# A change to a kernel

A Trainium2 kernel in raw Bass. Each change is traced through the code before it is run; then its result is given, and at the end why.

## The inputs

From the reference program:

~~~python
D_MODEL = 1024
BATCH = 1
SEQ = 512
DEPTH = 1
DEC_BATCH = 8
DEC_SEQ = 1
PAST_LEN = 4096
PAGE_SIZE = 128
PLE_DIM = 256
N_HEADS = 16
QK_NOPE = 64
QK_ROPE = 32
V_HEAD = 64
Q_LORA = 384
KV_LORA = 256
ROPE_THETA = 10000.0
ATTN_SCALE = (QK_NOPE + QK_ROPE) ** -0.5
Q_BLOCK = 128
C_CONV = 512
CONV_WIDTH = 31
CONV_STATE = CONV_WIDTH - 1
N_GROUPS = 4
EXPERTS_PER_GROUP = 8
N_EXPERTS = N_GROUPS * EXPERTS_PER_GROUP
TOP_K = 2
D_EXPERT = 256
MOE_BLOCK = 128
DN_ALPHA = (2 * DEPTH) ** 0.25
DN_BETA = (8 * DEPTH) ** -0.25
LN_EPS = 1e-5
RMS_EPS = 1e-6
NEG_INF = -1e30
OFF_KV = Q_LORA
OFF_KR = OFF_KV + KV_LORA
OFF_CONV = OFF_KR + QK_ROPE
OFF_GA = OFF_CONV + 2 * C_CONV
OFF_GB = OFF_GA + D_MODEL
D_IN = OFF_GB + D_MODEL
IN_OFFSETS = (OFF_KV, OFF_KR, OFF_CONV, OFF_GA, OFF_GB)
kernel_name = "hybrid_conv_mla_hiermoe_deepnorm_step"
~~~

The reference program's inputs, by name, type and shape:

~~~text
x_prompt: float32 [1, 512, 1024]
x_sample: float32 [8, 1, 1024]
cache_ckv: float32 [1, 320, 128, 256]
cache_krope: float32 [1, 320, 128, 32]
state_conv: float32 [1, 8, 30, 512]
page_table: int32 [8, 32]
p_prompt: float32 [1, 1, 512, 256]
p_sample: float32 [1, 8, 1, 256]
w_in: float32 [1, 1024, 3744]
q_norm_g: float32 [1, 384]
w_uq: float32 [1, 384, 1536]
kv_norm_g: float32 [1, 256]
w_uk: float32 [1, 256, 16, 64]
w_uv: float32 [1, 256, 16, 64]
w_o_attn: float32 [1, 1024, 1024]
w_dw: float32 [1, 31, 512]
b_dw: float32 [1, 512]
conv_ln_g: float32 [1, 512]
conv_ln_b: float32 [1, 512]
w_pw2: float32 [1, 512, 1024]
w_out: float32 [1, 1024, 1024]
ln1_g: float32 [1, 1024]
ln1_b: float32 [1, 1024]
w_group: float32 [1, 1024, 4]
w_router: float32 [1, 1024, 32]
w_gate: float32 [1, 32, 1024, 256]
w_up: float32 [1, 32, 1024, 256]
w_down: float32 [1, 32, 256, 1024]
ln2_g: float32 [1, 1024]
ln2_b: float32 [1, 1024]
w_ple_gate: float32 [1, 1024, 1024]
w_ple_proj: float32 [1, 256, 1024]
ple_norm_g: float32 [1, 1024]
~~~

## The kernel

This version passes the check below. Parts that the changes do not touch are left out, as marked.

~~~python
from contextlib import ExitStack
import numpy as np
import concourse.bass as bass
from concourse import mybir
F32 = mybir.dt.float32
I32 = mybir.dt.int32
U32 = mybir.dt.uint32
ALU = mybir.AluOpType
ACT = mybir.ActivationFunctionType
AX = mybir.AxisListType
P = 128
D = 1024
NPR = 512
NS = 8
T = NPR + NS
TH = T // 2
KD = D // P
# ... lines 18 to 24 left out
NA = KKV + 1 + KQ + 2 * KC
# ... lines 26 to 33 left out
NEXP, NGRP, EPG, DE = 32, 4, 8, 256
CAP = 64
EPAIRS = NEXP // 2
LOAD_ORDER = [0, 1, 2, 5, 6, 3, 7, 8, 9, 4, 10, 11, 12, 13, 14, 15]
SECOND = {3: EPAIRS, 4: EPAIRS + 1}
PASS = [(b, k) for k, w in enumerate(LOAD_ORDER) for b in (w, SECOND.get(w)) if b is not None]
NPASS = len(PASS)
LAST_USE = {k: i for i, (b, k) in enumerate(PASS)}
OVB = 2 * T // CAP
# ... lines 43 to 47 left out
EW = EW1 + 2 * D
TILES = 5
ROWS = [P, P, P, P, NS]
ORDER = [4, 0, 1, 2, 3]
ORDER2 = [0, 4, 1, 2, 3]
A_ORDER = [B_CQ, B_CQ + 1, B_CQ + 2] + [B_CA + c for c in range(2 * KC)] + [B_CKV, B_CKV + 1, B_KR]
UNITS = ([("a", b) for b in A_ORDER] + [("ks", 0)] + [("gb", j) for j in range(8)] + [("ga", j) for j in range(6)]
# ... lines 55 to 57 left out
def weights_of(i):
    kind, j = UNITS[i]
# ... lines 60 to 67 left out
def matmuls_of(q):
    kind, h = UNITS[q // 2][0], q % 2
# ... lines 70 to 72 left out
def place_behind(done):
    return min([q for q in range(2 * NU) if DONE[q] >= done], default=LAST)
K_AT = [place_behind(DONE[FIRST] + n * (DONE[LAST] - 2 * GAP - DONE[FIRST]) // (STEPS - 1)) for n in range(STEPS)]
T_AT = [place_behind(DONE[q] + GAP) for q in K_AT]
V_AT = [place_behind(DONE[q] + GAP) for q in T_AT[:-1]]
# ... lines 78 to 84 stand in the diff
R_EXP, R_EXP2, R_RANK, R_IDX, R_IDS, R_STEPS = 12, 17, 21, 46, 50, 61
HF_STEPS = 8
SCALE = float((NOPE + ROPE) ** -0.5)
ALPHA = float(2.0 ** 0.25)
LN_EPS, RMS_EPS = 1e-5, 1e-6
# ... lines 90 to 93 left out
CGID = CTHR + 8
CEID = CGID + 32
# ... lines 96 to 105 left out
VQG, VKG, VBD, VLG, VLB, VDW = 0, 3, 5, 9, 13, 17
NVEC = VDW + KC * CW
A_MIX = 0
A_OT = 4160
A_XT = 8320
A_HT = 12480
A_SIGB = A_HT + B_CA * T
A_EXT = A_HT + NA * T
# ... lines 114 to 149 left out
A_WBIG = A_EXT
# ... lines 151 to 155 left out
A_W0 = A_X1T + 1024
A_W1 = A_OT
A_W2 = A_WBIG
assert A_W2 + 2 * EW == A_X1
A_XG = A_MIX
A_XGT = A_XG + 2048
A_HS = A_XGT + 1024
A_HTS = A_HS + 512
assert A_HTS + 256 <= A_OT
A_Y = A_W1 + 2 * EW
A_PLT = A_Y + 2048
# ... lines 167 to 184 stand in the diff
    with ctx:
        def sb(name, shape, dt=F32):
            return ctx.enter_context(nc.sbuf_tensor(name, shape, dt))
        def sem(name):
            return ctx.enter_context(nc.semaphore(name))
        arena = sb("arena", [P, ARENA])
        ps = ctx.enter_context(nc.psum_tensor("ps", [P, 8, 512], F32))
        def at(off, n):
            return arena[:, off:off + n]
# ... lines 194 to 200 stand in the diff
        hTh = at(A_HT, NA * T).rearrange("p (b h t) -> p b h t", b=NA, h=2)
        w1 = at(A_W1R, 4 * KD * P).rearrange("p (s k m) -> p s k m", s=4, k=KD)
        ext = at(A_EXT, KC * (CW - 1 + NPR)).rearrange("p (c t) -> p c t", c=KC)
        exs = at(A_EXS, KC * NS * CW).rearrange("p (c b w) -> p c b w", c=KC, b=NS)
# ... lines 205 to 264 left out
        mv = sb("mv", [P, 2])
        rstd = sb("rstd", [P, 2])
# ... lines 267 to 275 left out
        gv, gi, ev, ei = by_tile(8), by_tile(8, U32), by_tile(8), by_tile(8, U32)
# ... lines 277 to 283 left out
        two, upto, before, place, far, near, shift = (route(32) for _ in range(7))
# ... lines 285 to 292 left out
        gates = sb("gates", [P, 2, TILES])
        slotu = sb("slotu", [P, 2, TILES], U32)
        ovf = sb("ovf", [1, 17])
        ovi = sb("ovi", [1, 17], I32)
        ovc = at(A_X1T, 512).rearrange("p (b e) -> p b e", b=16)[0:1]
        plc = at(A_X1T, 1024).rearrange("p (b e) -> p b e", b=32)[0:1]
# ... lines 299 to 305 stand in the diff
        sgE = at(A_HS, 256)
        hs = at(A_HS + 256, 256)
        htT = at(A_HTS, 256).rearrange("p (c n) -> p c n", c=2)
        yb = at(A_Y, 2 * D).rearrange("p (s n) -> p s n", s=2)
        ln2r = at(A_ROWS, 2 * D).rearrange("p (t n) -> p t n", t=2)
# ... lines 311 to 317 stand in the diff
        sqf = at(A_SQF, D)
        nparts = at(A_NP, D)
        pz = at(A_PZ, D)
# ... lines 321 to 326 stand in the diff
        s_wq = sem("s_wq")
        s_ini = sem("s_ini")
# ... lines 329 to 402 left out
        s_x1 = [sem(f"s_x1{t}") for t in range(TILES)]
        s_r = sem("s_r")
# ... lines 405 to 409 left out
        s_wx = [sem(f"s_w{q}") for q in range(3)]
# ... lines 411 to 432 stand in the diff
        s_hs = sem("s_hs")
        s_hb = sem("s_hb")
        s_pzd = sem("s_pzd")
        s_fy = sem("s_fy")
        s_yo = [sem("s_yoa"), sem("s_yob")]
        s_own = sem("s_own")
# ... lines 439 to 445 stand in the diff
                self.h = sem(n + "h")
                self.sg = sem(n + "sg")
# ... lines 448 to 451 left out
                self.ya = sem(n + "ya")
                self.yd = sem(n + "yd")
# ... lines 454 to 457 left out
        def narrow(bank, rows32, w):
            for k0 in (0, 4):
                for h in range(2):
                    for j in range(4):
                        y = nc.tensor.matmul(ps[32 * j:32 * j + 32, bank + h, :], rows32(k0 + j),
                                             w[:, k0 + j, h * 512:(h + 1) * 512], start=(k0 == 0), stop=(k0 == 4))
            return y
        def narrow_sum(bank, part, which):
            for h in range(2):
                y = nc.tensor.matmul(ps[0:NS, bank + h, :], con[:, CSUM + NS * which:CSUM + NS * (which + 1)],
# ... lines 468 to 477 stand in the diff
            for q in range(4):
                sp.dma_start(xT[:, 2 * q:2 * q + 2], a["xT"][:, 2 * q:2 * q + 2]).then_inc(s_x[q], 16)
            sp.dma_start(con[:], a["con"]).then_inc(s_con, 16)
# ... lines 481 to 499 left out
            for n in range(2, STEPS):
                if n == 8:
                    sp.wait_ge(s_gl, 2 * KC)
                    sp.dma_start(o["conv_p"], ext[:, :, NPR:NPR + CW - 1]).then_inc(s_out, 16)
# ... lines 504 to 538 left out
            sp.dma_start(lnr[:], a["lnrows"][:, 0:2]).then_inc(s_wb, 16)
            def expert_weights(s, x, e, down):
                lo, hi, done = (EW1, EW, s_wd) if down else (0, EW1, s_wx)
                e = slice(e, e + 1) if isinstance(e, int) else bass.ds(e, 1)
                sp.dma_start(wx[s][:, x, lo:hi], a["wexp"][e, :, lo:hi].rearrange("a p n -> (a p) n")
                             ).then_inc(done[s], 16)
# ... lines 545 to 548 left out
            sp.dma_start(wpp[:], a["w_plp"]).then_inc(s_plw, 16)
            sp.dma_start(plT[:], a["plT"]).then_inc(s_plw, 16)
# ... lines 551 to 553 left out
            def store_x1(u):
                t = ORDER[u]
                sp.wait_ge(s_fd, FD * (u + 1))
                sp.dma_start(x1d[t * P:t * P + ROWS[t]], x1[0:ROWS[t], t]).then_inc(s_x1[u], 16)
# ... lines 558 to 562 left out
            store_x1(TILES - 1)
# ... lines 564 to 570 stand in the diff
                sp.load(n, ids[0:1, 2 * LOAD_ORDER[k]:2 * LOAD_ORDER[k] + 2])
                sp.wait_ge(m.h, LAST_USE[k - 3] + 1)
                for x in range(2):
                    expert_weights(k % 3, x, sp.snap(n[x], min_val=0, max_val=NEXP - 1), 0)
            def down_weights(k):
                n = numbers[2 * (k % 3):2 * (k % 3) + 2]
                sp.wait_ge(m.y, LAST_USE[k - 3] + 1)
# ... lines 578 to 580 left out
            for k in range(3, EPAIRS):
                early = k + 1 < EPAIRS and LAST_USE[k - 2] == LAST_USE[k - 3] + 1
                if early:
                    gate_up_weights(k + 1)
# ... lines 585 to 600 stand in the diff
                sp.sem_inc(s_own, 1)
                for x in range(2):
                    e = sp.value_load(ovi[0:1, bass.ds(2 * (p - NPASS) + x, 1)], min_val=0, max_val=NEXP - 1)
# ... lines 604 to 616 stand in the diff
            sp.wait_ge(s_yo[0], 48)
# ... lines 618 to 620 left out
        def _(pe):
            mm = nc.tensor.matmul
# ... lines 623 to 628 left out
            def unit(i, half):
                kind, j = UNITS[i]
# ... lines 631 to 1051 left out
            def down(p, slot, loaded):
                pe.wait_ge(m.he, p + 1)
                if not (isinstance(p, int) and p == 0):
                    pe.wait_ge(m.ya, p)
                    pe.wait_ge(m.yd, p)
                pe.wait_ge(s_wd[slot], loaded)
                for c in range(2):
                    for h in range(2):
                        for x in range(2):
                            o0 = EW1 + c * D + h * 512
                            y = mm(ps[64 * x:64 * x + 64, 6 + h, :], htT[:, c, 64 * x:64 * x + 64],
                                   wx[slot][:, x, o0:o0 + 512], start=(c == 0), stop=(c == 1))
                y.then_inc(m.y, 1)
            pe.wait_ge(s_r, R_IDX)
# ... lines 1066 to 1071 stand in the diff
                if p + 1 < NPASS:
                    rows_in(p + 1, (p + 1) % 2, 16 * ((p + 1) // 2 + 1))
                if p > 0:
                    slot, n = weight_slot(PASS[p - 1][1])
                    down(p - 1, slot, 32 * n)
# ... lines 1077 to 1092 stand in the diff
                pe.wait_ge(s_hf, HF_STEPS * (u + 1))
                if u >= 1:
                    pe.wait_ge(s_hc, 2 * u)
# ... lines 1096 to 1128 stand in the diff
                            y = mm(ps[:, b + h, :], fbT[:, u % 2, k], plg[:, k, h * 512:(h + 1) * 512],
                                   start=(k == 0), stop=(k == KD - 1))
                        y.then_inc(s_h, 1)
        @block.scalar
        def _(act):
# ... lines 1134 to 1136 left out
            def soft_step(n):
                g = n % 8
                act.wait_ge(s_st, 2 * n + 2)
                if g > 0:
                    av(decay[:, n:n + 1], negm[:, n - 1:n], ACT.Exp, bias=negm[:, n:n + 1], scale=-1.0).then_inc(s_dc, 1)
# ... lines 1142 to 1147 left out
            for i in range(NU):
                kind, j = UNITS[i]
                pair = ps[:, 2 * (i % 2):2 * (i % 2) + 2, 0:TH]
                if 2 * i == QSUMS:
                    act.wait_ge(s_ss, 1)
                    av(tmph[:, 2], ps[:, 4:6, 0:TH], ACT.Sqrt, bias=eps[:, 0:1], scale=1.0 / QL).then_inc(s_rt, 1)
# ... lines 1154 to 1206 left out
                if (kind, j) == ("cs", 1):
                    for c in range(KC):
                        act.wait_ge(s_ln, 6 + c)
                        av(aT[:, c], aT[:, c], ACT.Silu, bias=vec[:, VLB + c:VLB + c + 1],
                           scale=vec[:, VLG + c:VLG + c + 1]).then_inc(s_sqc, 1)
            def out_n(p):
                act.wait_ge(s_gn, p + 1)
                for x in range(2):
                    av(qT[0:64, p % 4, x], ps[64 * x:64 * x + 64, 0, :], ACT.Copy).then_inc(s_nout, 1)
            def out_k(p, s):
                act.wait_ge(s_gk, p + 1)
                for x in range(2):
                    av(kT[0:64, s, x], ps[64 * x:64 * x + 64, 1, :], ACT.Copy).then_inc(s_kout, 1)
            def soft(p, x):
                hh = 2 * p + x
                for n, i in enumerate((0, 2, 1, 3)):
# ... lines 1223 to 1226 left out
                    av(q, q, ACT.Exp, bias=nb[:, x, i:i + 1], scale=SCALE, accum_out=rs[:, x, i:i + 1]).then_inc(s_ex, 1)
            def out_p(p, x):
# ... lines 1229 to 1231 left out
                for n, (bank, i) in enumerate(((7, 1), (6, 3))):
                    act.wait_ge(s_tp, 3 * hh + n + 2)
                    av(pT[:, x, 0:i + 1, i * P:(i + 1) * P], ps[:, bank, 0:(i + 1) * P].rearrange("p (j q) -> p j q", q=P),
                       ACT.Copy).then_inc(s_ta, 1)
            def out_o(p):
                act.wait_ge(s_o, p + 1)
                av(oT[:, p, 0:NPR], ps[:, 7, :], ACT.Copy).then_inc(s_ot, 1)
            out_n(0)
# ... lines 1240 to 1245 stand in the diff
                    out_p(p - 1, 1)
                soft(p, 0)
                if p + 1 < PAIRS and p % 2 == 0:
                    out_n(p + 1)
                if p == 0:
                    act.wait_ge(s_os, 1)
                    av(oT[:, :, NPR:T], ps[:, 5, 0:PAIRS * NS].rearrange("p (k b) -> p k b", k=PAIRS),
                       ACT.Copy).then_inc(s_ose, 1)
# ... lines 1254 to 1271 left out
            for u, t in enumerate(ORDER):
# ... lines 1273 to 1276 left out
                av(rstd[0:n, 0:1], mv[0:n, 1:2], ACT.Sqrt, bias=eps[0:n, 1:2]).then_inc(s_fa, 1)
            def ple_out(u):
                t, b = ORDER[u], 2 - 2 * (u % 2)
                n = ROWS[t]
                act.wait_ge(s_pp, u + 1)
                act.wait_ge(s_fx, u + 1)
                act.wait_ge(s_x1[u], 16)
                av(x1[0:n, t], ps[0:n, b:b + 2, :].rearrange("p h n -> p (h n)"), ACT.Copy).then_inc(s_ppe, 1)
            x1_out(TILES - 1)
            ple_out(0)
            act.wait_ge(s_r, R_EXP)
            av(gg[:], gx[:], ACT.Exp).then_inc(s_ra, 1)
            act.wait_ge(s_r, R_EXP2)
# ... lines 1290 to 1292 left out
            def rows_in(p):
                act.wait_ge(m.xt, p + 1)
                av(xgT[:, 0:4], ps[:, 0, :].rearrange("p (k n) -> p k n", k=4), ACT.Copy).then_inc(m.xa, 1)
            def gate(p):
                act.wait_ge(m.h, p + 1)
                av(sgE, ps[:, 2, 0:DE], ACT.Silu).then_inc(m.sg, 1)
            def rows_out(p, s, stored):
# ... lines 1300 to 1306 stand in the diff
                if p + 1 < NPASS:
                    rows_in(p + 1)
# ... lines 1309 to 1329 stand in the diff
                for h in range(2):
                    av(fbT[:, u % 2, 4 * h:4 * h + 4, 0:n], ps[:, 4 + h, :].rearrange("p (k n) -> p k n", k=4)[:, :, 0:n],
                       ACT.Copy).then_inc(s_hc, 1)
            def sigmoid(u):
                n, b = ROWS[ORDER2[u]], 2 * (u % 2)
                act.wait_ge(s_h, u + 1)
                if u >= 2:
                    act.wait_ge(s_pzd, u - 1)
                    act.wait_ge(s_hs, 2 * (u - 1))
                av(sg[0:n, u % 2], ps[0:n, b:b + 2, :].rearrange("p h n -> p (h n)"), ACT.Sigmoid).then_inc(s_hg, 1)
            def squares(u):
                n = ROWS[ORDER2[u]]
                act.wait_ge(s_pm, u + 1)
                av(sqf[0:n], sg[0:n, u % 2], ACT.Square, accum_out=rms[0:n, 0:1]).then_inc(s_hs, 1)
# ... lines 1344 to 1352 stand in the diff
            turned(1)
# ... lines 1354 to 1367 left out
            for h in range(2):
                act.wait_ge(s_h, TILES + h)
                av(sg[:, 0, 512 * h:512 * (h + 1)], ps[:, h, :], ACT.Sigmoid).then_inc(s_hg, 1)
                if h == 1:
                    av(rms[:, 5:6], eps[:, 0:1], ACT.Sqrt)
                act.wait_ge(s_pm, TILES + h)
# ... lines 1374 to 1376 left out
            av(rms[:, 1:2], rms[:, 0:1], ACT.Sqrt, bias=eps[:, 0:1], scale=1.0 / D).then_inc(s_hs, 1)
        @block.vector
        def _(dve):
# ... lines 1380 to 1385 stand in the diff
            v.memset(qn, 0.0).then_inc(s_ini, 1)
            v.memset(fin[:], 0.0).then_inc(s_ini, 1)
            dve.wait_ge(s_ini, N_INI)
# ... lines 1389 to 1395 left out
            def conv_s():
                e3 = exw.rearrange("p (b w) -> p b w", b=NS)
                for c in range(KC):
# ... lines 1399 to 1402 left out
                    v.tensor_reduce(aT[:, c, NPR:T], e3, AX.X, ALU.add).then_inc(s_sc, 1)
                    dve.wait_ge(s_sc, 3 * c + 2)
                    v.tensor_scalar(aT[:, c, NPR:T], aT[:, c, NPR:T], vec[:, VBD + c:VBD + c + 1], None,
                                    ALU.add).then_inc(s_sc, 1)
# ... lines 1407 to 1440 left out
            def summed(n):
                r = n // 8
                dve.wait_ge(s_vs, n + 1)
                if n % 8 == 0:
                    v.tensor_copy(osum[:, r], ps[:, 7, 0:KVL]).then_inc(s_oa, 1)
                else:
                    dve.wait_ge(s_dc, n - n // 8)
                    dve.wait_ge(s_oa, n)
                    v.scalar_tensor_tensor(out=osum[:, r], in0=osum[:, r], scalar=decay[:, n:n + 1],
                                           in1=ps[:, 7, 0:KVL], op0=ALU.mult, op1=ALU.add).then_inc(s_oa, 1)
# ... lines 1451 to 1462 left out
            for i in range(NU):
                kind, j = UNITS[i]
# ... lines 1465 to 1569 left out
            def scale(p, x):
# ... lines 1571 to 1704 left out
            def step(ins):
                ins.then_inc(s_r, 1)
                count[0] += 1
                dve.wait_ge(s_r, count[0])
# ... lines 1709 to 1805 left out
            step(v.tensor_copy(ovi[:], ovf[:]))
            dve.wait_ge(s_ra, 1)
            step(v.tensor_reduce(gv[:, :, 0], gg, AX.X, ALU.add))
            step(v.reciprocal(gv[:, :, 1], gv[:, :, 0]))
# ... lines 1810 to 1816 stand in the diff
                dve.wait_ge(m.xt, p + 1)
                v.tensor_copy(xgT[:, 4:8], ps[:, 1, :].rearrange("p (k n) -> p k n", k=4)).then_inc(m.xd, 1)
            def hidden(p):
                dve.wait_ge(m.sg, p + 1)
# ... lines 1821 to 1824 left out
            def rows_out(p, s, stored):
# ... lines 1826 to 1832 stand in the diff
                if p + 1 < NPASS:
                    rows_in(p + 1)
# ... lines 1835 to 1859 stand in the diff
                n = ROWS[t]
# ... lines 1861 to 1870 stand in the diff
                dve.wait_ge(s_pzd, u + 1)
# ... lines 1872 to 1874 left out
                if u >= 2:
# ... lines 1876 to 1896 stand in the diff
            last(3)
            for h in range(2):
                q = sg[:, 0, 512 * h:512 * (h + 1)]
                dve.wait_ge(s_hg, TILES + h)
                v.tensor_tensor(q, q, x1[:, ORDER2[-1], 512 * h:512 * (h + 1)], ALU.mult).then_inc(s_pm, 1)
                dve.wait_ge(s_pm, TILES + h)
                dve.wait_ge(s_fy, TILES - 1)
                v.tensor_tensor(pz[:, 512 * h:512 * (h + 1)], q, pgr[:, 512 * h:512 * (h + 1)], ALU.mult).then_inc(s_pzd, 1)
            dve.wait_ge(s_hs, 2 * TILES)
            v.tensor_tensor(rms[:, 0:1], rms[:, 3:4], rms[:, 4:5], ALU.add).then_inc(s_hb, 1)
# ... lines 1907 to 1909 left out
            dve.wait_ge(s_pzd, TILES + 1)
            dve.wait_ge(s_yo[0], 32)
            v.scalar_tensor_tensor(out=yo[:, 0], in0=pz, scalar=rms[:, 2:3], in1=fx[:, ORDER2[-1]], op0=ALU.mult,
                                   op1=ALU.add).then_inc(s_fy, 1)
        @block.gpsimd
        def _(pool):
            gp = nc.gpsimd
# ... lines 1917 to 1932 left out
            for s in range(2):
# ... lines 1934 to 1941 stand in the diff
            def block_of(p):
                return PASS[p][0] if p < NPASS else p
            def gather(p):
# ... lines 1945 to 1947 left out
                gp.indirect_dma_start(xg[:, p % 2], None, x1d, bass.IndirectOffsetOnAxis(ap=idx[:, b:b + 1], axis=0),
                                     bounds_check=T - 1, oob_is_err=False).then_inc(s_xg[p % 2], 16)
            def scatter(p):
                pool.wait_ge(m.ya, p + 1)
                pool.wait_ge(m.yd, p + 1)
                b = block_of(p)
                gp.indirect_dma_start(ybd, bass.IndirectOffsetOnAxis(ap=idy[:, b:b + 1], axis=0), yb[:, p % 2], None,
# ... lines 1955 to 1984 stand in the diff
    con[:, CI:CI + P] = np.eye(P)
    con[:, C1:C1 + P] = 1.0
    con[:, CU:CU + P] = q[:, None] < q[None, :]
    con[:, CM + 384:CM + 512] = np.where(q[None, :] <= q[:, None], 0.0, NEG)
# ... lines 1989 to 2020 left out
def laid_out(i):
# ... lines 2022 to 2028 left out
    def blocks(w):
# ... lines 2030 to 2051 left out
    con, rope = constants()
# ... lines 2053 to 2058 left out
    out = {
        "xT": chunks(x.T), "x": x, "w1": w1, "wuq": wuq, "ukt": ukt, "wpair": wpair, "wrope": wrope, "wo": blocks(i["w_o_attn"][0]),
        "w_out": chunks(i["w_out"][0]),
        "w_rt": chunks(np.concatenate([i["w_group"][0], i["w_router"][0]], 1)),
        "wexp": np.concatenate([ex.reshape(NEXP, P, -1), dn.reshape(NEXP, P, -1)], -1),
        "w_plg": chunks(i["w_ple_gate"][0]), "w_plp": chunks(i["w_ple_proj"][0]), "plT": chunks(ple.T),
# ... lines 2065 to 2070 stand in the diff
def kernel(**inputs):
    import concourse.bacc as bacc
    from concourse.bass_utils import run_bass_kernel_spmd
    arrays = laid_out({n: np.asarray(v) for n, v in inputs.items()})
# ... lines 2075 to 2088 left out
~~~

## The check

Each version is built for the chip and then run in the instruction-level simulator with its race detector on. The run must end, and the outputs must be finite and agree with the reference within bounds. A version can fail by a data race, a semaphore race, a deadlock, NaN or inf, wrong values, a read of memory that it has not written, or a refusal by the build. The simulator fills memory that was never written with NaN and refuses most reads of bytes that still belong to an earlier tile.

## Change 1, to the kernel above

~~~diff
--- before.py
+++ after.py
@@ -78,7 +78,7 @@
 K_STEP, T_STEP, V_STEP = ({q: n for n, q in enumerate(places)} for places in (K_AT, T_AT, V_AT))
 assert len(K_STEP) == len(T_STEP) == STEPS and len(V_STEP) == STEPS - 1
 TAPS_AT, TAPS_END = 2 * AT["a", B_CKV], 2 * AT["cs", 0] - 2
-N_INI = 7
+N_INI = 8
 N_NRM = 4 + 5 + 3
 CONV_STEPS = KC * CW
 LN_STEPS, FD = 10, 7
@@ -167,18 +167,29 @@
 assert A_PLT + 2 * T <= A_EXT
 A_WPP = A_Y
 A_PG = A_X1T
-A_PLG = A_W1
-A_ROWS = A_W1 + 8192
-A_FX = A_W2
-A_FBT = A_FX + TILES * D
+DIRECT = 2
+NVIA = NPASS - DIRECT
+ACOLS = (T + CAP - 1) // CAP * CAP
+A_HOT = A_PLT
+assert A_HOT + DIRECT * ACOLS <= A_EXT
+A_FX = A_W1
+A_YL = {0: A_FX + TILES * D, 1: A_FX + (TILES + 2) * D, 4: A_FX + (TILES + 4) * D}
+A_OY = A_FX + (TILES + 6) * D
+assert A_OY + D <= A_W1 + 2 * EW
+A_PLG = A_W2
+A_ROWS = A_W2 + 8192
+A_YL[2] = A_ROWS + 2 * D
+assert A_YL[2] + 2 * D <= A_W2 + 2 * EW
+A_YL[3] = A_YL[0]
+A_FBT = A_W0
 A_SG = A_FBT + 2 * D
 A_SQF = A_SG + 2 * D
 A_NP = A_SQF + D
 A_PZ = A_NP + D
-assert A_PZ + D <= A_W2 + 2 * EW
-A_YL = A_W0
-A_OUT = A_YL + 2 * TILES * D
+A_OUT = A_PZ + D
 assert A_OUT + 2 * D <= A_W0 + 2 * EW
+A_OHOT = A_HS
+assert A_OHOT + ACOLS <= A_OT
 ARENA = max(A_END1, A_W0 + 2 * EW)
 def decoder_layer(nc, a, o):
     ctx = ExitStack()
@@ -194,7 +205,7 @@
         con = sb("con", [P, NCON])
         vec = sb("vec", [P, NVEC])
         pages = sb("pages", [1, NS * NPAGES], I32)
-        eps = sb("eps", [P, 2])
+        eps = sb("eps", [P, 3])
         ident, ones, utri, maskw = con[:, CI:CI + P], con[:, C1:C1 + P], con[:, CU:CU + P], con[:, CM:CM + 512]
         xT = at(A_XT, KD * T).rearrange("p (k t) -> p k t", k=KD)
         hT = at(A_HT, NA * T).rearrange("p (b t) -> p b t", b=NA)
@@ -299,7 +310,7 @@
         ids = pages[0:1, 0:NEXP]
         idx = sb("idx", [P, NPB + 2], U32)
         idy = sb("idy", [P, NPB + 2], U32)
-        idc = sb("idc", [P, 4], U32)
+        idc = sb("idc", [P, 5], U32)
         wx = [at(off, 2 * EW).rearrange("p (x n) -> p x n", x=2) for off in (A_W0, A_W1, A_W2)]
         xg = at(A_XG, 2 * D).rearrange("p (s n) -> p s n", s=2)
         xgT = at(A_XGT, KD * P).rearrange("p (k n) -> p k n", k=KD)
@@ -311,7 +322,13 @@
         pgr = at(A_PG, D)
         plg = at(A_PLG, KD * D).rearrange("p (k n) -> p k n", k=KD)
         fx = at(A_FX, TILES * D).rearrange("p (t n) -> p t n", t=TILES)
-        yl = at(A_YL, 2 * TILES * D).rearrange("p (t k n) -> p t k n", t=TILES, k=2)
+        yl = [at(A_YL[t], 2 * D).rearrange("p (k n) -> p k n", k=2) for t in range(TILES)]
+        hot = at(A_HOT, DIRECT * ACOLS).rearrange("p (i n) -> p i n", i=DIRECT)
+        ohot = at(A_OHOT, ACOLS)
+        oy = at(A_OY, D)
+        gsl = sb("gsl", [P, NPASS + 1])
+        tok = sb("tok", [P, DIRECT + 1])
+        tok9 = sb("tok9", [P, DIRECT + 1, ACOLS // CAP])
         fbT = at(A_FBT, 2 * D).rearrange("p (s k n) -> p s k n", s=2, k=KD)
         sg = at(A_SG, 2 * D).rearrange("p (s n) -> p s n", s=2)
         yo = at(A_OUT, 2 * D).rearrange("p (s n) -> p s n", s=2)
@@ -321,6 +338,7 @@
         parts = at(A_X1T, D)
         x1d = nc.dram_tensor("x1_scratch", (T, D), F32, kind="Internal").ap()
         ybd = nc.dram_tensor("y_scratch", (2 * T, D), F32, kind="Internal").ap()
+        gd = nc.dram_tensor("gate_scratch", (2 * T, 1), F32, kind="Internal").ap()
         s_con = sem("s_con")
         s_x = [sem("s_x" + x) for x in "abcd"]
         s_w1 = [sem("s_w1" + x) for x in "abcd"]
@@ -411,22 +429,23 @@
         s_wd = [sem(f"s_d{q}") for q in range(3)]
         s_plw = sem("s_plw")
         s_plg = sem("s_plg")
-        s_pg = sem("s_pg")
         s_pp = sem("s_pp")
         s_ppe = sem("s_ppe")
         s_xz = sem("s_xz")
         s_xg = [sem("s_xga"), sem("s_xgb")]
         s_yw = [sem("s_ywa"), sem("s_ywb")]
-        s_ovd = sem("s_ovd")
+        s_zf = sem("s_zf")
+        s_gs = sem("s_gs")
+        s_hot = sem("s_hot")
+        s_dp = sem("s_dp")
+        s_acp = sem("s_acp")
+        s_odp = sem("s_odp")
+        s_oad = sem("s_oad")
         s_yl = [sem(f"s_yl{t}") for t in range(TILES)]
-        s_g0 = sem("s_g0")
-        s_fxl = sem("s_fxl")
         s_hf = sem("s_hf")
         s_hr = sem("s_hr")
         s_ht = sem("s_ht")
         s_hc = sem("s_hc")
-        s_np = sem("s_np")
-        s_npc = sem("s_npc")
         s_h = sem("s_h")
         s_hg = sem("s_hg")
         s_pm = sem("s_pm")
@@ -439,7 +458,6 @@
         class Moe:
             def __init__(self, n):
                 self.ic = sem(n + "ic")
-                self.jc = sem(n + "jc")
                 self.xt = sem(n + "xt")
                 self.xa = sem(n + "xa")
                 self.xd = sem(n + "xd")
@@ -468,10 +486,11 @@
                                      part[:, h * 512:(h + 1) * 512], start=True, stop=True)
             return y
         def overflow(eng, blocks, body):
-            with eng.Fori(0, OVB // 4) as i:
-                for s in range(2):
-                    with eng.If(blocks > 4 * i + 2 * s):
-                        body(NPASS + 2 * i + s, s, i)
+            with eng.If(blocks > 0):
+                with eng.Fori(0, OVB // 4) as i:
+                    for s in range(2):
+                        with eng.If(blocks > 4 * i + 2 * s):
+                            body(NPASS + 2 * i + s, s, i)
         block = ctx.enter_context(nc.Block())
         @block.sync
         def _(sp):
@@ -564,7 +583,11 @@
             expert_weights(2, 1, 5, 0)
             sp.wait_ge(s_r, R_STEPS)
             expert_weights(2, 1, 5, 1)
-            sp.dma_start(pgr[:], a["lnrows"][:, 4]).then_inc(s_pg, 16)
+            sp.dma_start(pgr[:], a["lnrows"][:, 4]).then_inc(s_plw, 16)
+            for k in range(2):
+                sp.dma_start(gd[k * T:k * T + NPR].rearrange("(t p) o -> p (t o)", p=P), gates[:, k, 0:TILES - 1],
+                             allow_slow_non_contiguous=True).then_inc(s_zf, 16)
+                sp.dma_start(gd[k * T + NPR:(k + 1) * T], gates[0:NS, k, TILES - 1:TILES]).then_inc(s_zf, 16)
             sp.wait_ge(s_r, R_IDS)
             def gate_up_weights(k):
                 n = numbers[2 * (k % 3):2 * (k % 3) + 2]
@@ -585,16 +608,33 @@
                 down_weights(k)
                 if k + 1 < EPAIRS and not early:
                     gate_up_weights(k + 1)
+            def load_x(u):
+                t = ORDER2[u]
+                sp.dma_start(fx[0:ROWS[t], t], x1d[t * P:t * P + ROWS[t]]).then_inc(s_yl[u], 16)
+            def load_results(u):
+                t = ORDER2[u]
+                n = ROWS[t]
+                for k in range(2):
+                    sp.dma_start(yl[t][0:n, k], ybd[k * T + t * P:k * T + t * P + n]).then_inc(s_yl[u], 16)
             sp.wait_ge(m.y, LAST_USE[EPAIRS - 3] + 1)
+            for u in range(TILES):
+                sp.wait_ge(s_x1[u], 16)
+            for u in range(3):
+                load_x(u)
+            for x in range(2):
+                sp.wait_ge(s_yw[x], 16 * NVIA // 2)
+            for u in range(3):
+                load_results(u)
+            sp.wait_ge(m.y, LAST_USE[EPAIRS - 2] + 1)
             for k in range(2):
                 sp.dma_start(ln2r[:, k], a["lnrows"][:, 2 + k]).then_inc(s_plg, 16)
             for k in range(KD):
                 sp.dma_start(plg[:, k], a["w_plg"][:, k]).then_inc(s_plg, 16)
-            sp.wait_ge(m.y, LAST_USE[EPAIRS - 2] + 1)
-            for u, t in enumerate(ORDER):
-                sp.wait_ge(s_x1[u], 16)
-                sp.dma_start(fx[0:ROWS[t], t], x1d[t * P:t * P + ROWS[t]]).then_inc(s_fxl, 16)
-            sp.wait_ge(s_r, R_STEPS)
+            load_x(3)
+            load_results(3)
+            load_x(4)
+            sp.wait_ge(s_hot, 3 * DIRECT + 2)
+            load_results(4)
             blocks = sp.value_load(ovi[0:1, 16:17], min_val=0, max_val=OVB)
             def weights(p, s, i):
                 sp.wait_ge(m.y, p)
@@ -604,13 +644,6 @@
                     for down in range(2):
                         expert_weights(OV_SLOT, x, e, down)
             overflow(sp, blocks, weights)
-            sp.wait_ge(s_ovd, 1)
-            for x in range(2):
-                sp.wait_ge(s_yw[x], 16 * NPASS // 2)
-            for u, t in enumerate(ORDER2):
-                n = ROWS[t]
-                for k in range(2):
-                    sp.dma_start(yl[0:n, t, k], ybd[k * T + t * P:k * T + t * P + n]).then_inc(s_yl[u], 16)
             for u, t in enumerate(ORDER2):
                 sp.wait_ge(s_fy, u + 1)
                 sp.dma_start(o["y"][t * P:t * P + ROWS[t]], yo[0:ROWS[t], u % 2]).then_inc(s_yo[u % 2], 16)
@@ -1066,6 +1099,8 @@
             pe.wait_ge(s_ppe, TILES - 1)
             rows_in(0, 0, 16)
             pe.wait_ge(s_ppe, TILES)
+            pe.wait_ge(s_r, R_STEPS)
+            blocks = pe.value_load(ovi[0:1, 16:17], min_val=0, max_val=OVB)
             for p, (b, k) in enumerate(PASS):
                 slot, n = weight_slot(k)
                 gate_up(p, slot, 32 * n)
@@ -1077,16 +1112,39 @@
                 turn_h(p)
             slot, n = weight_slot(EPAIRS - 1)
             down(NPASS - 1, slot, 32 * n)
-            pe.wait_ge(s_r, R_STEPS)
-            blocks = pe.value_load(ovi[0:1, 16:17], min_val=0, max_val=OVB)
             def extra(p, s, i):
                 loaded = 32 * (2 * i + s + OV_LOADS + 1)
                 rows_in(p, s, 16 * (i + NPASS // 2 + 1))
                 gate_up(p, OV_SLOT, loaded)
                 turn_h(p)
+                pe.wait_ge(s_oad, TILES * (p - NPASS) + 1)
                 down(p, OV_SLOT, loaded)
+                pe.wait_ge(m.ya, p + 1)
+                pe.wait_ge(m.yd, p + 1)
+                pe.wait_ge(s_hot, 3 * DIRECT + 2 + 3 * (p - NPASS) + 3)
+                for t in range(TILES):
+                    pe.wait_ge(s_oad, TILES * (p - NPASS) + t + 1)
+                    for h in range(2):
+                        y = mm(ps[0:ROWS[t], 6 + h, :], ohot[:, t * P:t * P + ROWS[t]], oy[:, h * 512:(h + 1) * 512],
+                               start=True, stop=True)
+                    y.then_inc(s_odp, 1)
             overflow(pe, blocks, extra)
-            pe.wait_ge(s_ovd, 1)
+            def direct(u):
+                t, b = ORDER2[u], (0, 2, 6, 6, 6)[u]
+                n = ROWS[t]
+                if u == 0:
+                    pe.wait_ge(s_hot, 3 * DIRECT)
+                if u >= 3:
+                    pe.wait_ge(s_hf, HF_STEPS * (u - 1) + 2)
+                for i in range(DIRECT):
+                    if u == 0:
+                        pe.wait_ge(m.ya, NVIA + i + 1)
+                        pe.wait_ge(m.yd, NVIA + i + 1)
+                    for h in range(2):
+                        y = mm(ps[0:n, b + h, :], hot[:, i, t * P:t * P + n], yb[:, (NVIA + i) % 2, h * 512:(h + 1) * 512],
+                               start=(i == 0), stop=(i == DIRECT - 1))
+                        if i == DIRECT - 1:
+                            y.then_inc(s_dp, 1)
             def turn_x2(u):
                 t = ORDER2[u]
                 n = ROWS[t]
@@ -1096,33 +1154,27 @@
                 for k in range(KD):
                     y = tr(ps[:, 4 + k // 4, (k % 4) * P:(k % 4) * P + n], fx[0:n, t, k * P:(k + 1) * P], ident[0:n, 0:n])
                 y.then_inc(s_ht, 1)
+            for u in range(3):
+                direct(u)
+            turn_x2(0)
             pe.wait_ge(s_plg, 16 * (KD + 2))
-            turn_x2(0)
             for u, t in enumerate(ORDER2):
-                b = 2 * (u % 2)
+                b, n = 2 * (u % 2), ROWS[t]
                 pe.wait_ge(s_hc, 2 * (u + 1))
-                if u >= 2 and u != 3:
+                if u >= 2:
                     pe.wait_ge(s_hg, u - 1)
-                if u == 1:
-                    narrow(6, lambda k: fbT[:, 1, k, 0:32], plg).then_inc(s_np, 1)
-                elif u < TILES - 1:
+                if u < TILES - 1:
                     for k in range(KD):
-                        if k == KD // 2 and u == 0:
-                            turn_x2(1)
-                        if k == KD // 2 and u == 2:
-                            pe.wait_ge(s_npc, 1)
-                            narrow_sum(2, nparts, 1).then_inc(s_h, 1)
-                            turn_x2(3)
-                        if k == KD // 2 and u == 3:
-                            turn_x2(4)
-                        if k == 0 and u == 3:
-                            pe.wait_ge(s_hg, 2)
+                        if k == KD // 2 and u >= 1:
+                            turn_x2(u + 1)
                         for h in range(2):
-                            y = mm(ps[:, b + h, :], fbT[:, u % 2, k], plg[:, k, h * 512:(h + 1) * 512],
+                            y = mm(ps[0:n, b + h, :], fbT[:, u % 2, k, 0:n], plg[:, k, h * 512:(h + 1) * 512],
                                    start=(k == 0), stop=(k == KD - 1))
                     y.then_inc(s_h, 1)
                     if u == 0:
-                        turn_x2(2)
+                        turn_x2(1)
+                    if u in (0, 2):
+                        direct(3 + u // 2)
                 else:
                     for h in range(2):
                         for k in range(KD):
@@ -1240,6 +1292,7 @@
             out_k(0, 0)
             act.wait_ge(s_new, 3)
             av(fin[:, 4:8], fin[:, 0:4], ACT.Exp).then_inc(s_fe2, 1)
+            act.dma_start(ybd, a["zeros"]).then_inc(s_zf, 16)
             for p in range(PAIRS):
                 q = 1 - p % 2
                 if p > 0:
@@ -1300,7 +1353,11 @@
                 act.wait_ge(m.y, p + 1)
                 if stored is not None:
                     act.wait_ge(s_yw[s], stored)
-                av(yb[:, s, 0:512], ps[:, 6, :], ACT.Copy).then_inc(m.ya, 1)
+                act.wait_ge(s_gs, 16 * (p + 1))
+                b = PASS[p][0]
+                av(yb[:, s, 0:512], ps[:, 6, :], ACT.Copy, scale=gsl[:, b:b + 1]).then_inc(m.ya, 1)
+            act.wait_ge(s_r, R_STEPS)
+            blocks = act.value_load(ovi[0:1, 16:17], min_val=0, max_val=OVB)
             rows_in(0)
             for p in range(NPASS):
                 gate(p)
@@ -1309,21 +1366,17 @@
                 if p > 0:
                     rows_out(p - 1, (p - 1) % 2, 16 * ((p - 1) // 2) if p > 2 else None)
             rows_out(NPASS - 1, 1, 16 * (NPASS // 2 - 1))
-            act.wait_ge(s_r, R_STEPS)
-            blocks = act.value_load(ovi[0:1, 16:17], min_val=0, max_val=OVB)
             def extra(p, s, i):
                 rows_in(p)
                 gate(p)
-                rows_out(p, s, 16 * (i + NPASS // 2))
+                act.wait_ge(m.y, p + 1)
+                act.wait_ge(s_gs, 16 * (p + 1))
+                av(oy[:, 0:512], ps[:, 6, :], ACT.Copy, scale=gsl[:, NPASS:NPASS + 1]).then_inc(m.ya, 1)
             overflow(act, blocks, extra)
-            def scaled(u):
-                t = ORDER2[u]
-                n = ROWS[t]
-                av(fx[0:n, t], fx[0:n, t], ACT.Copy, scale=ALPHA).then_inc(s_g0, 1)
             def root(u):
                 n = ROWS[ORDER2[u]]
                 act.wait_ge(s_hf, HF_STEPS * u + 5)
-                av(rstd[0:n, 0:1], mv[0:n, 1:2], ACT.Sqrt, bias=eps[0:n, 1:2]).then_inc(s_hr, 1)
+                av(rstd[0:n, 0:1], mv[0:n, 1:2], ACT.Sqrt, bias=eps[0:n, 2:3]).then_inc(s_hr, 1)
             def turned(u):
                 n = ROWS[ORDER2[u]]
                 act.wait_ge(s_ht, u + 1)
@@ -1344,9 +1397,6 @@
                 act.wait_ge(s_hs, 2 * u + 1)
                 av(rms[0:n, 1:2], rms[0:n, 0:1], ACT.Sqrt, bias=eps[0:n, 0:1], scale=1.0 / D).then_inc(s_hs, 1)
             av(rms[:, 5:6], eps[:, 0:1], ACT.Sqrt)
-            act.wait_ge(s_fxl, 16 * TILES)
-            for u in range(TILES):
-                scaled(u)
             root(0)
             turned(0)
             root(1)
@@ -1380,6 +1430,7 @@
             v = nc.vector
             v.memset(eps[:, 0:1], RMS_EPS).then_inc(s_ini, 1)
             v.memset(eps[:, 1:2], LN_EPS).then_inc(s_ini, 1)
+            v.memset(eps[:, 2:3], LN_EPS / ALPHA ** 2).then_inc(s_ini, 1)
             v.memset(ext[:, :, 0:CW - 1], 0.0).then_inc(s_ini, 1)
             v.memset(qlat, 0.0).then_inc(s_ini, 1)
             v.memset(qrz, 0.0).then_inc(s_ini, 1)
@@ -1810,7 +1861,8 @@
             dve.wait_ge(s_ra, 2)
             step(v.tensor_scalar(gv[:, :, 2], gf, 1.0, None, ALU.add))
             step(v.reciprocal(gv[:, :, 3], gv[:, :, 2]))
-            step(v.tensor_tensor(gates[:, 0], gv[:, :, 3], gv[:, :, 1], ALU.mult))
+            step(v.scalar_tensor_tensor(out=gates[:, 0], in0=gv[:, :, 3], scalar=1.0 / ALPHA, in1=gv[:, :, 1],
+                                        op0=ALU.mult, op1=ALU.mult))
             step(v.tensor_tensor(gates[:, 1], gates[:, 0], gf, ALU.mult))
             assert count[0] == R_STEPS, count
             def rows_in(p):
@@ -1826,7 +1878,26 @@
                 dve.wait_ge(m.y, p + 1)
                 if stored is not None:
                     dve.wait_ge(s_yw[s], stored)
-                v.tensor_copy(yb[:, s, 512:1024], ps[:, 7, :]).then_inc(m.yd, 1)
+                dve.wait_ge(s_gs, 16 * (p + 1))
+                b = PASS[p][0]
+                v.tensor_scalar(yb[:, s, 512:1024], ps[:, 7, :], gsl[:, b:b + 1], None, ALU.mult).then_inc(m.yd, 1)
+            def one_hot(out, i, col, sem, done):
+                n = ACOLS // CAP
+                o3 = out.rearrange("p (j c) -> p j c", c=CAP)
+                v.tensor_copy(tok[:, i:i + 1], col).then_inc(sem, 1)
+                dve.wait_ge(sem, done + 1)
+                v.tensor_scalar(tok9[:, i], con[:, CEID:CEID + n], -float(CAP), tok[:, i:i + 1], ALU.mult, ALU.add).then_inc(sem, 1)
+                dve.wait_ge(sem, done + 2)
+                v.tensor_tensor(o3, con[:, CEID:CEID + CAP].unsqueeze(1).to_broadcast([P, n, CAP]),
+                                tok9[:, i].unsqueeze(2).to_broadcast([P, n, CAP]), ALU.is_equal).then_inc(sem, 1)
+            def summed_first(u):
+                t = ORDER2[u]
+                n = ROWS[t]
+                dve.wait_ge(s_yl[u], 48)
+                for k in range(2):
+                    v.tensor_tensor(fx[0:n, t], fx[0:n, t], yl[t][0:n, k], ALU.add).then_inc(s_hot, 1)
+                    dve.wait_ge(s_hot, 3 * DIRECT + k + 1)
+            blocks = dve.value_load(ovi[0:1, 16:17], min_val=0, max_val=OVB)
             rows_in(0)
             for p in range(NPASS):
                 hidden(p)
@@ -1835,25 +1906,45 @@
                 if p > 0:
                     rows_out(p - 1, (p - 1) % 2, 16 * ((p - 1) // 2) if p > 2 else None)
                 hidden_out(p)
+                if p == NVIA // 2:
+                    dve.wait_ge(s_pp, TILES)
+                    for i in range(DIRECT):
+                        b = PASS[NVIA + i][0]
+                        one_hot(hot[:, i], i, idx[:, b:b + 1], s_hot, 3 * i)
+            summed_first(0)
             rows_out(NPASS - 1, 1, 16 * (NPASS // 2 - 1))
-            blocks = dve.value_load(ovi[0:1, 16:17], min_val=0, max_val=OVB)
             def extra(p, s, i):
                 rows_in(p)
                 hidden(p)
                 hidden_out(p)
-                rows_out(p, s, 16 * (i + NPASS // 2))
+                dve.wait_ge(m.y, p + 1)
+                dve.wait_ge(s_gs, 16 * (p + 1))
+                v.tensor_scalar(oy[:, 512:1024], ps[:, 7, :], gsl[:, NPASS:NPASS + 1], None, ALU.mult).then_inc(m.yd, 1)
+                dve.wait_ge(m.ic, 3 * (p - NPASS + 1))
+                one_hot(ohot, DIRECT, idc[:, 4:5], s_hot, 3 * DIRECT + 2 + 3 * (p - NPASS))
+                for t in range(TILES):
+                    n = ROWS[t]
+                    dve.wait_ge(s_odp, TILES * (p - NPASS) + t + 1)
+                    dve.wait_ge(s_yl[ORDER2.index(t)], 16)
+                    v.tensor_tensor(fx[0:n, t], fx[0:n, t], ps[0:n, 6:8, :].rearrange("p h n -> p (h n)"),
+                                    ALU.add).then_inc(s_oad, 1)
+                dve.wait_ge(s_oad, TILES * (p - NPASS) + TILES + 1)
+            dve.sem_inc(s_oad, 1)
             overflow(dve, blocks, extra)
             def front(u):
                 t, b = ORDER2[u], HF_STEPS * u
                 n = ROWS[t]
                 x = fx[0:n, t]
-                dve.wait_ge(s_yl[u], 32)
-                dve.wait_ge(s_g0, u + 1)
-                y = yl[0:n, t]
-                for k in range(2):
-                    v.scalar_tensor_tensor(out=x, in0=y[:, k], scalar=gates[0:n, k, t:t + 1], in1=x,
-                                           op0=ALU.mult, op1=ALU.add).then_inc(s_hf, 1)
-                    dve.wait_ge(s_hf, b + k + 1)
+                pb = (0, 2, 6, 6, 6)[u]
+                if u == 0:
+                    dve.wait_ge(s_hot, 3 * DIRECT + 2)
+                else:
+                    dve.wait_ge(s_acp, 2 * u)
+                for h in range(2):
+                    dve.wait_ge(s_dp, 2 * u + h + 1)
+                    v.tensor_tensor(x[:, h * 512:(h + 1) * 512], x[:, h * 512:(h + 1) * 512], ps[0:n, pb + h, :],
+                                    ALU.add).then_inc(s_hf, 1)
+                dve.wait_ge(s_hf, b + 2)
                 norm(n, x, s_hf, b + 2, s_hr, u + 1, ln2r[:, 0], ln2r[:, 1])
             def gated(u):
                 t = ORDER2[u]
@@ -1861,10 +1952,6 @@
                 q = sg[0:n, u % 2]
                 dve.wait_ge(s_hg, u + 1)
                 v.tensor_tensor(q, q, x1[0:n, t], ALU.mult).then_inc(s_pm, 1)
-                dve.wait_ge(s_pm, u + 1)
-                if u >= 1:
-                    dve.wait_ge(s_fy, u)
-                v.tensor_tensor(pz[0:n], q, pgr[0:n], ALU.mult).then_inc(s_pzd, 1)
             def last(u):
                 t = ORDER2[u]
                 n = ROWS[t]
@@ -1876,21 +1963,18 @@
                     dve.wait_ge(s_yo[u % 2], 16 * (u // 2))
                 v.scalar_tensor_tensor(out=yo[0:n, u % 2], in0=pz[0:n], scalar=rms[0:n, 2:3], in1=fx[0:n, t],
                                        op0=ALU.mult, op1=ALU.add).then_inc(s_fy, 1)
-            dve.wait_ge(s_ovd, 1)
             dve.wait_ge(s_plg, 16 * (KD + 2))
-            dve.wait_ge(s_pg, 16)
+            dve.wait_ge(s_plw, 48)
             dve.wait_ge(s_ppe, TILES)
             front(0)
             front(1)
             front(2)
             gated(0)
-            dve.wait_ge(s_np, 1)
-            v.tensor_copy(nparts, ps[:, 6:8, :].rearrange("p h n -> p (h n)")).then_inc(s_npc, 1)
+            front(3)
             last(0)
-            front(3)
             gated(1)
+            front(4)
             last(1)
-            front(4)
             gated(2)
             last(2)
             gated(3)
@@ -1934,8 +2018,9 @@
                 for x in range(2):
                     gp.tensor_copy(kT[64:128, s, x], hT[64:128, B_KR, 0:NPR]).then_inc(s_kf, 1)
             pool.wait_ge(s_f, TILES)
+            gp.memset(gsl[:], 0.0).then_inc(s_xz, 1)
             gp.memset(xg, 0.0).then_inc(s_xz, 1)
-            pool.wait_ge(s_xz, 1)
+            pool.wait_ge(s_xz, 2)
             pool.wait_ge(s_r, R_IDX)
             for u in range(TILES):
                 pool.wait_ge(s_x1[u], 16)
@@ -1955,30 +2040,52 @@
                                      bounds_check=2 * T - 1, oob_is_err=False).then_inc(s_yw[p % 2], 16)
             for p in range(4):
                 gather(p)
+            pool.wait_ge(s_zf, 80)
+            def slot_gates(p):
+                b = block_of(p)
+                gp.indirect_dma_start(gsl[:, b:b + 1], None, gd, bass.IndirectOffsetOnAxis(ap=idy[:, b:b + 1], axis=0),
+                                     bounds_check=2 * T - 1, oob_is_err=False).then_inc(s_gs, 16)
+            slot_gates(0)
             for p in range(NPASS):
+                if p + 1 < NPASS:
+                    slot_gates(p + 1)
                 if p + 4 < NPASS + 2:
                     gather(p + 4)
-                scatter(p)
-            pool.wait_ge(s_r, R_STEPS)
+                if p < NVIA:
+                    scatter(p)
             blocks = pool.value_load(ovi[0:1, 16:17], min_val=0, max_val=OVB)
             def extra(p, s, i):
                 pool.wait_ge(m.xt, p + 1)
                 gp.tensor_copy(idc[:, s:s + 1], idx[:, bass.ds(p + 2, 1)]).then_inc(m.ic, 1)
-                gp.tensor_copy(idc[:, 2 + s:3 + s], idy[:, bass.ds(p, 1)]).then_inc(m.jc, 1)
-                pool.wait_ge(m.ic, p - NPASS + 1)
-                pool.wait_ge(m.jc, p - NPASS + 1)
+                gp.tensor_copy(idc[:, 2:3], idy[:, bass.ds(p, 1)]).then_inc(m.ic, 1)
+                gp.tensor_copy(idc[:, 4:5], idx[:, bass.ds(p, 1)]).then_inc(m.ic, 1)
+                pool.wait_ge(m.ic, 3 * (p - NPASS + 1))
                 pool.sem_inc(s_own, 1)
                 gp.indirect_dma_start(xg[:, s], None, x1d, bass.IndirectOffsetOnAxis(ap=idc[:, s:s + 1], axis=0),
                                      bounds_check=T - 1, oob_is_err=False).then_inc(s_xg[s], 16)
-                pool.wait_ge(m.ya, p + 1)
-                pool.wait_ge(m.yd, p + 1)
-                pool.sem_inc(s_own, 1)
-                gp.indirect_dma_start(ybd, bass.IndirectOffsetOnAxis(ap=idc[:, 2 + s:3 + s], axis=0), yb[:, s], None,
-                                     bounds_check=2 * T - 1, oob_is_err=False).then_inc(s_yw[s], 16)
-                pool.wait_ge(s_yw[s], 16 * (i + NPASS // 2 + 1))
+                gp.indirect_dma_start(gsl[:, NPASS:NPASS + 1], None, gd, bass.IndirectOffsetOnAxis(ap=idc[:, 2:3], axis=0),
+                                     bounds_check=2 * T - 1, oob_is_err=False).then_inc(s_gs, 16)
+                pool.wait_ge(s_oad, TILES * (p - NPASS) + TILES + 1)
                 pool.sem_inc(s_own, 1)
             overflow(pool, blocks, extra)
-            pool.sem_inc(s_ovd, 1)
+            def summed(u):
+                t = ORDER2[u]
+                n = ROWS[t]
+                pool.wait_ge(s_yl[u], 48)
+                for k in range(2):
+                    gp.tensor_tensor(fx[0:n, t], fx[0:n, t], yl[t][0:n, k], ALU.add).then_inc(s_acp, 1)
+                    pool.wait_ge(s_acp, 2 * u + k - 1)
+            def weighted(u):
+                n = ROWS[ORDER2[u]]
+                pool.wait_ge(s_pm, u + 1)
+                if u >= 1:
+                    pool.wait_ge(s_fy, u)
+                gp.tensor_tensor(pz[0:n], sg[0:n, u % 2], pgr[0:n], ALU.mult).then_inc(s_pzd, 1)
+            pool.wait_ge(s_plw, 48)
+            for u in range(1, TILES):
+                summed(u)
+            for u in range(TILES - 1):
+                weighted(u)
 def constants():
     con = np.zeros((P, NCON), np.float32)
     q = np.arange(P)
@@ -2065,6 +2172,7 @@
         "kv": np.concatenate([ckT, krT, ckv], 2),
         "state": state, "vec": vec, "con": con, "rope": rope,
         "lnrows": np.broadcast_to(rows[None], (P, 5, D)), "pages": steps.reshape(1, -1),
+        "zeros": np.zeros((2 * T, D), np.float32),
     }
     return {n: np.ascontiguousarray(v) for n, v in out.items()}
 OUTS = {"y": (T, D), "ckv": (P, KKV, T), "krope": (ROPE, T), "conv_p": (P, KC, CW - 1), "conv_s": (P, KC, NS, CW)}
~~~

### Trace

1. Hunks in order.
- N_INI goes from 7 to 8, and `eps` gains column 2.
- Arena: fx, yl[0], yl[1], yl[4] and oy in W1. plg, ln2r and yl[2] in W2. fbT, sg, sqf, pz and yo in W0. hot over plT, ohot over hs.
- New tensors: gsl, tok, tok9, idc of 5 columns, DRAM gd.
- Semaphores removed: s_pg, s_ovd, s_g0, s_fxl, s_np, s_npc, jc. Added: s_zf, s_gs, s_hot, s_dp, s_acp, s_odp, s_oad.
- `overflow` gains an outer If.
- SP: pgr now counts on s_plw; gates go to gd; loads of x and results are regrouped.
- PE: overflow is summed through banks 6 and 7; `direct` uses banks 0/1, 2/3 and 6/7; the narrow gate product is gone.
- ACT: zeros go to ybd; gate scaling happens on evacuation; the ALPHA scaling is removed.
- DVE: scaled gates, one_hot, summed_first, new front; pz moves to Pool.
- Pool: slot_gates, 16 scatters in place of 18, `summed`, `weighted`.
- Host: zeros input.

2. Arena sizes. EW1 is not printed, but gate and up for D=1024, DE=256 take 8*512=4096 columns, so EW=6144 and 2*EW=12288. W1 holds 5D+6D+1D=12288, which is exact. W2 holds 8192+2048+2048=12288, also exact. W0 holds 9D=9216. ACOLS is (520+63)//64*64=576. ohot occupies 576 columns from A_HS, over sgE, hs and 64 columns of htT. In `extra` it is written after `dve.wait_ge(m.y, p + 1)`, when `down` has finished reading htT. The next gate waits for m.h, which PE reaches only after its ohot matmuls.

3. Weight-slot reuse. LOAD_ORDER has 16 entries and SECOND adds two, so NPASS=18 and NVIA=16. Weights 13 sit in W1, 14 in W2, 15 in W0. SP waits LAST_USE[13]+1 before fx and yl in W1, and LAST_USE[14]+1 before plg, ln2r and yl[2] in W2. fbT in W0 follows turn_x2, hence the last down. yl[3] shares yl[0]: t=3 is u=4, and `sp.wait_ge(s_hot, 3 * DIRECT + 2)` is 8. Six increments come from one_hot and two from summed_first(0), the last reader of yl[0].

4. Does summed_first(0), placed before rows_out(17), lock up? It needs s_yl[0]=48, so SP needs s_yw of 16*16//2=128 on each parity. Scatters 0 to 15 give eight each. Scatter 15 needs ya and yd of 16, which come from rows_out(15) in trip p=16. SP's m.y bound is LAST_USE[13]+1=16. Nothing waits for rows_out(17), so the chain ends.

5. yb reuse at the tail: rows_out(16) and rows_out(17) wait for 128, all eight scatters of their parity. Their yb slots then stay for `direct`, which waits m.ya and m.yd of 17 and 18.

6. PSUM in the tail. direct(0), direct(1), direct(2) use 0/1, 2/3, 6/7 after ya and yd of 18. direct(3) waits s_hf 8*2+2=18, the two adds of front(2) out of bank 6/7. direct(4) waits 26, front(3). h(0) in 0/1 waits s_hc 2 and h(1) in 2/3 waits s_hc 4; both lie behind that u's front. Without an overflow block, no pair is left unordered here.

7. Tail deadlock? DVE runs front(0..2), gated(0), front(3), last(0). front(3) needs s_acp 6 and s_dp 8. Pool issues summed(1..4) before any weighted, and the loads for u=4 need only s_hot 8. PE issues direct(3) at u=0. s_acp waits are 1,2,...,8, which match. weighted(u) waits s_fy u before pz is overwritten. This order can finish.

8. Gate values. gates[:,0] now carries 1/ALPHA and gates[:,1] inherits it. x is no longer multiplied by ALPHA, and root uses LN_EPS/ALPHA**2, so the normalised result is the same. gsl is zeroed before the indirect reads, and s_xz is awaited at 2. s_zf receives five DMAs: one zeros and four gate stores, and `pool.wait_ge(s_zf, 80)` wants all of them.

9. one_hot subtracts 64*j from the token and compares with con columns CEID to CEID+63. The lines filling those columns are left out, so this stays open.

10. Now s_gs. Pool issues `slot_gates(0)`, and trip p=0 issues `slot_gates(1)` with no wait between them. Both end in `.then_inc(s_gs, 16)`. ACT and DVE read gsl for pass 0 after `wait_ge(s_gs, 16 * (p + 1))`, that is 16. Is slot_gates(0) certain to be complete then? The Trainium skill, in "DMA: Bandwidth & Descriptors", says two DMAs in flight on one semaphore can fill each other's count, and that the same queue gives no completion order. With 8 engines of each done, the value is 16 and neither column has fully landed.

11. Middle trip p=7: slot_gates(8) follows scatter(6), which waited ya=7 and so s_gs≥112. slot_gates(7) may still be in flight. The wait of rows_out(7) is 128, and DMA 8 can supply part of it. Last: slot_gates(17) is issued in trip 16 beside slot_gates(16), for the wait of 272. Could gather(p+4) between them serve as a barrier? It comes after both issues and waits on no s_gs. The weakness is there on every trip. By contrast the old streams use s_x[q], s_xg[p%2], s_yw[p%2] and s_wx[slot], one count per item in flight.

12. s_plw has the same shape. w_plp and plT gave 32; pgr now adds a third 16 after s_r reaches R_STEPS. The PE wait of the PLE projection is left out, so whether it can be met by pgr is not decidable from print. DVE and Pool wait 48, the full total, which is sound.

13. s_yl[u] receives x and two results. The overflow body waits 16 before adding to fx, though two result loads may be in flight too. For u=1 that wait can be met by result loads. This needs blocks>0. Other readers wait 48.

14. Remaining legality: Pool's tensor_tensor reads only SBUF; `scale=gsl[:, b:b+1]` is a per-partition pointer and s_gs is the only thing ordering it; the indirect DMA is issued from Pool. s_oad starts with one sem_inc, so the first `pe.wait_ge(s_oad, 1)` and the later counts of 5 per block agree.

15. Weighing. Without an overflow block, layout, bank use, algebra and tail order hold on the printed lines. The fault met first is s_gs: the wait for 16 in pass 0 can be met by increments of either of two gate-gather DMAs, and it recurs in every pass without needing overflow. The unordered read of gsl is its consequence, so a data race is the second candidate. The remaining doubt is whether the detector treats DMAs of one Pool queue as ordered. Forecast: a semaphore race on s_gs.

Verdict before the run: it fails with a semaphore race (chance of passing: 24 in 100).

### Result

The version failed with a semaphore race.

~~~text
SemaphoreRace: DVE (I-8173) waits for semaphore $217 s_gs >= 16, which can be met by Pool (I-9371) (incremented it to 16) and also by Pool (I-9374) (incremented it to 32): on hardware the wait may pass after either.
~~~

## Trying a fix

Step 10 found this fault: the DVE wait I-8173 for `s_gs` 16 counts Pool's I-9371 and can also be met by I-9374, likely `slot_gates(0)` and `slot_gates(1)`. Pool must see each gather complete before issuing the next. Step 13's `s_yl` wait of 16 is the same slip.

~~~diff
--- before.py
+++ after.py
@@ -1926,5 +1926,5 @@
                     n = ROWS[t]
                     dve.wait_ge(s_odp, TILES * (p - NPASS) + t + 1)
-                    dve.wait_ge(s_yl[ORDER2.index(t)], 16)
+                    dve.wait_ge(s_yl[ORDER2.index(t)], 48)
                     v.tensor_tensor(fx[0:n, t], fx[0:n, t], ps[0:n, 6:8, :].rearrange("p h n -> p (h n)"),
                                     ALU.add).then_inc(s_oad, 1)
@@ -2049,4 +2049,5 @@
             for p in range(NPASS):
                 if p + 1 < NPASS:
+                    pool.wait_ge(s_gs, 16 * (p + 1))
                     slot_gates(p + 1)
                 if p + 4 < NPASS + 2:
@@ -2054,4 +2055,5 @@
                 if p < NVIA:
                     scatter(p)
+            pool.wait_ge(s_gs, 16 * NPASS)
             blocks = pool.value_load(ovi[0:1, 16:17], min_val=0, max_val=OVB)
             def extra(p, s, i):
~~~

Each later `s_gs` increment now follows the counted ones, and the wait for 288 covers the first overflow gather. Pool waits only on gathers already issued, and SP issues all `s_yl` loads before its overflow branch, so no cycle appears. No semaphore is added. The remaining risks are faults hidden behind this one: the shared `s_plw`, whose PE wait is left out, the constants from CEID and the new tail. These keep the chance moderate. Chance of passing: 73 in 100.

The patched version passed the check.

The run confirms that the message is gone and none follows; the patched version was not run on a chip. The patch cures the fault but adds more order than needed. "Pool must see each gather complete before issuing the next" is too strong: by the printed order one semaphore per parity would serve, since `scatter(p)` waits for the `m.ya` and `m.yd` of `rows_out(p)` before `slot_gates(p + 2)` is issued. The "likely" can be dropped: only gate gathers raise `s_gs`, so the increments to 16 and 32 in the message are those of `slot_gates(0)` and `slot_gates(1)`. Given up is the overlap of `slot_gates(p)` with `slot_gates(p + 1)`. The wait for 288 and the `s_yl` hunk were not tested alone. Both matter only where an overflow block is run, and what is printed does not show whether the check exercised one.

## Why change 1 failed

The rule is in the Trainium skill's "DMA: Bandwidth & Descriptors": up to 16 engines finish independently, so DMAs in flight on one semaphore can fill each other's count. Before the change `front` took `gates` directly, with no gather to await.

A chip is exposed too. Column 0 of `gsl` could be partly landed, leaving the memset's zeros as the scale of some rows of `yb`. The page reports stale partitions from this pattern on trn2.

The trace in hindsight. Step 10 decided it; step 11 showed that it recurs. Steps 11 and 15 overstate one thing: the weakness is not on every trip or in every pass. Trip 17 issues no gate gather, and the wait of pass 17 is 288, the full total of the 18 gathers, so without overflow it is sound. With overflow, the first gather of the overflow body could add to that count. Three smaller statements are too broad. In step 1, `pz` moves to Pool only for the first four tiles; the two halves of the last tile stay on DVE. In step 4, "Nothing waits for rows_out(17)" holds only of the chain traced there, since `direct(0)` waits for `m.ya` and `m.yd` of 18. In step 6, the first two products of `direct(0)`, those of `i = 0` into banks 0 and 1, wait only for 17. Step 2 took EW1 as 4096 from left-out lines; step 9 left the CEID columns open, and step 12 the projection's wait on `s_plw`. The patched version's pass shows only that the simulator accepts those points in that version, and nothing about the chip. Step 15's doubt is settled for this pair: the checker does not take the completion increments of two gathers to be ordered because both were issued from the Pool queue. Step 13's second fault, the wait for 16 on `s_yl` before the add into `fx`, is absent from the patched version, which waits for 48; whether it would be reported alone was not run.

To carry over. For each wait for at least a count, look at every increment of that semaphore which the wait does not count. It is safe when it is ordered after the wait, or after the increments that the wait counts; for DMAs, the order of issue on one queue gives neither.
